# A change to a kernel

A Trainium2 kernel in raw Bass. Each change is traced through the code before it is run; then its result is given, and at the end why.

## The inputs

From the reference program:

~~~python
D_MODEL = 1024
BATCH = 1
SEQ = 1024
DEPTH = 2
DEC_BATCH = 8
DEC_SEQ = 1
PAST_LEN = 4096
PAGE_SIZE = 128
HEAD_DIM = 64
N_Q_HEADS = 8
N_KV_HEADS = 2
Q_PER_KV = N_Q_HEADS // N_KV_HEADS
ATTN_DIM = N_Q_HEADS * HEAD_DIM
KV_DIM = N_KV_HEADS * HEAD_DIM
CONV_GROUPS = 8
CONV_DIM = CONV_GROUPS * HEAD_DIM
MIX_DIM = ATTN_DIM + CONV_DIM
IN_DIM = ATTN_DIM + 2 * KV_DIM + 3 * CONV_DIM
WINDOW = 128
ATTN_BLOCK = 128
CONV_K = 3
ROPE_THETA = 10000.0
N_GROUPS = 4
EXPERTS_PER_GROUP = 8
N_EXPERTS = N_GROUPS * EXPERTS_PER_GROUP
TOP_K = 2
D_EXPERT = 512
MOE_BLOCK = 256
LN_EPS = 1e-5
DEEPNORM_ALPHA = (2 * DEPTH) ** 0.25
DEEPNORM_BETA = (8 * DEPTH) ** -0.25
kernel_name = 'hymba_swa_sinkconv_hmoe_step'
_drawn_inputs = setup_inputs
def setup_inputs(seed: int = 0) -> dict:
    key = jax.random.key(seed)
    ks = jax.random.split(key, 20)
    def nrm(k, shape, scale):
        return jax.random.normal(k, shape, jnp.float32) * scale
    buf = min(WINDOW, PAST_LEN)
    return {
        'x_prompt': nrm(ks[0], (BATCH, SEQ, D_MODEL), 1.0),
        'x_sample': nrm(ks[1], (DEC_BATCH, DEC_SEQ, D_MODEL), 1.0),
        'cache_k_win': nrm(ks[2], (DEPTH, DEC_BATCH, buf, N_KV_HEADS, HEAD_DIM), 1.0),
        'cache_v_win': nrm(ks[3], (DEPTH, DEC_BATCH, buf, N_KV_HEADS, HEAD_DIM), 1.0),
        'state_conv': nrm(ks[4], (DEPTH, DEC_BATCH, CONV_K - 1, CONV_DIM), 1.0),
        'w_in': nrm(ks[5], (DEPTH, D_MODEL, IN_DIM), D_MODEL ** -0.5),
        'w_o': nrm(ks[6], (DEPTH, MIX_DIM, D_MODEL), MIX_DIM ** -0.5 * DEEPNORM_BETA),
        'attn_sinks': nrm(ks[7], (DEPTH, N_Q_HEADS), 0.5),
        'conv_w': nrm(ks[8], (DEPTH, CONV_K, CONV_DIM), CONV_K ** -0.5),
        'ln1_g': 1.0 + nrm(ks[9], (DEPTH, D_MODEL), 0.02),
        'ln1_b': nrm(ks[10], (DEPTH, D_MODEL), 0.02),
        'w_router_group': nrm(ks[11], (DEPTH, D_MODEL, N_GROUPS), D_MODEL ** -0.5),
        'b_router_group': nrm(ks[12], (DEPTH, N_GROUPS), 0.01),
        'w_router_expert': nrm(ks[13], (DEPTH, D_MODEL, N_EXPERTS), D_MODEL ** -0.5),
        'b_router_expert': nrm(ks[14], (DEPTH, N_EXPERTS), 0.01),
        'w_gate': nrm(ks[15], (DEPTH, N_EXPERTS, D_MODEL, D_EXPERT), D_MODEL ** -0.5),
        'w_up': nrm(ks[16], (DEPTH, N_EXPERTS, D_MODEL, D_EXPERT), D_MODEL ** -0.5),
        'w_down': nrm(ks[17], (DEPTH, N_EXPERTS, D_EXPERT, D_MODEL), D_EXPERT ** -0.5 * DEEPNORM_BETA),
        'ln2_g': 1.0 + nrm(ks[18], (DEPTH, D_MODEL), 0.02),
        'ln2_b': nrm(ks[19], (DEPTH, D_MODEL), 0.02),
    }
def setup_inputs(seed=0):
    import zlib
    import numpy as np
    out = dict(_drawn_inputs(seed))
    spreads = {}
    factors = {'attn_sinks': 42.527, 'b_router_expert': 16.948, 'b_router_group': 8.0}
    for name, (base, spread) in spreads.items():
        noise = np.random.default_rng([zlib.crc32(name.encode()), seed]).standard_normal(out[name].shape)
        drawn = base * np.exp(spread * noise) if base else spread * noise
        out[name] = __import__('jax').numpy.asarray(drawn.astype(out[name].dtype))
    for name, factor in factors.items():
        out[name] = (out[name] * factor).astype(out[name].dtype)
    return out
~~~

## The kernel

This version passes the check below. Parts that the changes do not touch are left out, as marked.

~~~python
from contextlib import ExitStack, contextmanager
import numpy as np
import concourse.bass as bass
from concourse import mybir
F32 = mybir.dt.float32
I32 = mybir.dt.int32
ALU = mybir.AluOpType
ACT = mybir.ActivationFunctionType
AX = mybir.AxisListType
P = 128
DM = 1024
KD = DM // P
DEPTH = 2
SEQ = 1024
NS = 8
T = SEQ + NS
NB = SEQ // P
# ... lines 18 to 25 left out
CG = 4
NTILE = 6 + 3 * CG
CH = T // 3
NCH = 3
OVER = 22
FIRST = 2
WIDE = 18
NPAIR = NE - WIDE
NMID = FIRST + NPAIR
TAIL = NE - 6
TURNS3 = ((NE + 2) // 3, (NE + 1) // 3, NE // 3)
HALF = P // 2
QUART = P // 4
MID = HALF + QUART
FULL = FIRST + 2
EARLY_PAIRS = 6
NBLK = NE + OVER
ALPHA = (2 * DEPTH) ** 0.25
EPS = 1e-5
EPS2 = EPS / ALPHA ** 2
OVER_STEPS = 28
BIG = 1e30
BASE = 2
NONE = 4096
EARLY = NT - 2
# ... lines 51 to 57 stand in the diff
    def __init__(self, eng, sem, passed=None):
        self.eng, self.sem, self.base, self.n, self.passed = eng, sem, 0, 0, passed
    def mark(self, ins):
        ins.then_inc(self.sem, 1)
        self.n += 1
    def wait(self):
        self.eng.wait_ge(self.sem, self.base + self.n)
        if self.passed is not None:
            settle(self.eng, self.passed)
    def link(self, ins):
        self.mark(ins)
        self.wait()
    @contextmanager
    def loop(self, count, per):
        base, n = self.base, self.n
        if self.passed is not None:
            settle(self.eng, self.passed)
        with self.eng.Fori(0, count) as i:
            self.base, self.n = base + n + i * per, 0
            yield i
            assert self.n == per, self.n
        self.base, self.n = base, n + count * per
def build(nc, a):
    ctx = ExitStack()
    with ctx:
# ... lines 83 to 88 left out
        rows_of = a["ytok"].rearrange("k t d -> (k t) d")
        ident = sb("ident", [P, P])
# ... lines 91 to 95 left out
        masks = sb("masks", [P, 3, 2 * P])
        cosT = sb("cosT", [P, T])
        sinT = sb("sinT", [P, T])
# ... lines 99 to 103 left out
        sinks = sb("sinks", [P, DEPTH * NH])
        sinkc = sb("sinkc", [64, DEPTH])
        convw = sb("convw", [P, DEPTH, CG, 3])
        wr = sb("wr", [P, DEPTH, KD, NR])
        br = sb("br", [P, DEPTH, NR])
# ... lines 109 to 150 left out
        xT = at(0, KD, T)
        zT = at(8256, 6, T)
        gT = at(14448, CG, T)
        wring = at(18576, 3, DM)
        ztmp = at(21648, 3, T)
        rot = at(24744, 2, CH)
        cbuf, hbuf, bbuf = at(24400, T), at(25432, T), at(26464, T)
        u = at(27496, SEQ + 2)
        acc = at(28528, SEQ)
# ... lines 160 to 192 left out
        before = ws(288, NT, NE)
# ... lines 194 to 228 left out
        both_s = at(27496, DM, parts=2 * NS)
# ... lines 230 to 232 left out
        ps = ctx.enter_context(nc.psum_tensor("ps", [P, 8, 512], F32))
        s = {n: sem(n) for n in (
            "const_in", "init", "copied", "ident_in", "xt_mm", "xt_a", "x2_ready", "x2_out", "l2_stat", "l2_rstd", "l2_sum", "l2_mean", "l2_square",
            *(f"l2_in{t}" for t in range(NT)), *(f"l2_both{t}" for t in range(SUMMED, NT)), "l2_mm", "l2_used",
# ... lines 237 to 252 left out
        SIGNALS = {
            "sync": (
                "const_in", "copied", "ident_in", *(f"l2_in{t}" for t in range(NT)), "lnp_in", "ov_w", "small_out", "smp_in", "state_in", "w_in0",
# ... lines 256 to 278 left out
        def _(sp):
            raise_to_base(sp, "sync")
            consts = [
                (upper, a["c_upper"]), (iota, a["c_iota"]),
                (masks, a["c_masks"]), (cosT, a["c_cos"]), (sinT, a["c_sin"]), (rank_desc, a["c_desc"]),
# ... lines 284 to 287 left out
            for l in range(DEPTH):
# ... lines 289 to 293 left out
            def x_tile(t):
                sp.dma_start(xin[t][0:tile_rows(t)], a["x_all"][t * P:t * P + tile_rows(t), :]
                             ).then_inc(s[f"l2_in{t}"], 16)
# ... lines 297 to 300 left out
            sp.dma_start(ident[:], a["c_ident"]).then_inc(s["ident_in"], 16)
# ... lines 302 to 310 left out
            for l in range(DEPTH):
# ... lines 312 to 336 left out
                def x1_out(b, slot, rows, pos):
                    sp.wait_ge(s["x1_ready"], BASE + NT * l + pos + 1)
                    settle(sp, s["sp_passed"])
                    for k in range(2):
                        sp.dma_start(rows_of[ds(k * T + b * P, rows), :], x1[0:rows, slot]
# ... lines 342 to 355 left out
                sp.dma_start(a["o_kp"][l], zT[:, 0, SEQ - P:SEQ]).then_inc(s["small_out"], 16)
                sp.dma_start(a["o_vp"][l], zT[:, 5, SEQ - P:SEQ]).then_inc(s["small_out"], 16)
# ... lines 358 to 411 left out
                if l < DEPTH - 1:
# ... lines 413 to 415 left out
                        w_tile(c, slot, c * NCH)
                sp.wait_ge(s["rk_done"], BASE + l + 1)
                settle(sp, s["sp_passed"])
                with sp.If(sp.value_load(over[0:1, OVER:OVER + 1], min_val=0, max_val=OVER) > 0):
                    sp.wait_ge(s["dn_mm"], BASE + NE * (l + 1) + 2)
                    settle(sp, s["sp_passed"])
                    with sp.Fori(0, OVER) as o:
                        sp.wait_ge(s["ov_dn"], BASE + OVER * l + o)
                        settle(sp, s["sp_passed"])
                        e = sp.value_load(over[0:1, ds(o, 1)], min_val=0, max_val=NE - 1)
                        for dst, w in ((wg[2], "w_gate"), (wu[2], "w_up")):
                            sp.dma_start(dst, a[w][l, e].rearrange("(p k) f -> p k f", p=P)
                                         ).then_inc(s["ov_w"], 16)
                        sp.dma_start(wd[0], a["w_down"][l, e].rearrange("(p k) f -> p k f", p=P)
                                     ).then_inc(s["ov_w"], 16)
                with sp.Else():
                    sp.sem_inc(s["ov_w"], 48 * OVER)
                sp.wait_ge(s["ov_out"], BASE + OVER * (l + 1))
                settle(sp, s["sp_passed"])
                sp.wait_ge(s["sc_out0"], 16 * (NE // 2) * (l + 1))
                sp.wait_ge(s["sc_out1"], 16 * (NE // 2) * (l + 1))
                settle(sp, s["sp_passed"])
                def first_in(t):
                    sp.dma_start(xin[t][0:tile_rows(t)], rows_of[t * P:t * P + tile_rows(t), :]
# ... lines 440 to 453 stand in the diff
                        if 0 < t < SUMMED:
                            first_in(SUMMED + t - 1)
                else:
                    for t in range(NT):
                        both_in(t)
                for t in range(NT):
                    sp.wait_ge(s["x2_ready"], BASE + NT * (l + 1) + t + 1)
                    settle(sp, s["sp_passed"])
                    sp.dma_start(a["y_all"][l + 1, t * P:t * P + tile_rows(t), :], xin[t][0:tile_rows(t)]
                                 ).then_inc(s["x2_out"], 16)
                sp.wait_ge(s["x2_out"], BASE + 16 * NT * (l + 1))
                settle(sp, s["sp_passed"])
        @block.tensor
        def _(pe):
            raise_to_base(pe, "tensor")
            mm = nc.tensor.matmul
            tr = nc.tensor.transpose
            pe.sem_inc(s["proj_mm"], 6)
            pe.sem_inc(s["wo_mm"], 2)
            pe.sem_inc(s["gu_mm"], 6)
            pe.sem_inc(s["dn_mm"], 2)
# ... lines 475 to 483 stand in the diff
                for h in range(2):
                    bank, cols = 2 * (t % ring) + h, slice(h * 512, (h + 1) * 512)
                    if t == NB:
                        last = mm(ps[0:NS, bank, :], both8[:], both_s[:, cols], start=True, stop=True)
                    else:
                        mm(ps[0:HALF, bank, :], both[:], xin[t][:, cols], start=True, stop=True)
                        last = mm(ps[HALF:P, bank, :], both[:], second[t][:, cols], start=True, stop=True)
                last.then_inc(s["l2_mm"], 1)
            for l in range(DEPTH):
                def x_turned(t):
                    rows = P if t < NB else NS
                    bank = 4 + 2 * (t % 2) if l == 0 else 4
                    pe.wait_ge(s["x2_ready"], BASE + NT * l + t + 1)
                    pe.wait_ge(s["xt_a"], BASE + NT * l + t + (1 if l == 0 else 2))
                    if rows < P:
                        settle(pe, s["pe_passed"])
                    for k in range(KD):
                        last = tr(ps[:, bank + k // 4, (k % 4) * P:(k % 4) * P + rows],
                                  xin[t][0:rows, k * P:(k + 1) * P], ident[0:rows, 0:rows])
                    last.then_inc(s["xt_mm"], 1)
                def first_project(c, ch, needs):
                    i = NCH * ch + c
                    pe.wait_ge(s[f"w_in{c}"], BASE + 16 * (6 * l + 1))
                    bank = c if l == 0 else 6 + i % 2
                    pe.wait_ge(s["act_ev"], BASE + NTILE * NCH * l + 6 + max(i - (2 if l == 0 else 1), 0))
                    pe.wait_ge(s["xt_a"], BASE + NT * l + 2 + needs)
                    for k in range(KD):
                        last = mm(ps[:, bank, 0:CH], wring[:, c, k * P:(k + 1) * P],
                                  xT[:, k, ch * CH:(ch + 1) * CH], start=(k == 0), stop=(k == KD - 1))
                    last.then_inc(s["proj_mm"], 1)
# ... lines 514 to 519 stand in the diff
                        x_turned(TURNED_WITH[c, ch])
                    first_project(c, ch, (3, 6, 9)[ch])
                pe.wait_ge(s["const_in"], BASE + 16 * N_CONST)
                pe.wait_ge(s["init"], BASE + 5)
                def project(c, slot, half, turn):
                    pe.wait_ge(s[f"w_in{slot}"], BASE + 16 * (6 * l + turn + 1))
                    for ch in range(NCH):
                        pe.wait_ge(s["act_ev"], BASE + (l * NTILE + c) * NCH + ch + 1)
                        for k in range(KD):
                            last = mm(ps[:, 3 * half + ch, 0:CH], wring[:, slot, k * P:(k + 1) * P],
                                      xT[:, k, ch * CH:(ch + 1) * CH], start=(k == 0), stop=(k == KD - 1))
                        last.then_inc(s["proj_mm"], 1)
                for c in range(3, 6):
                    project(c, c % 3, c % 2, c // 3)
                def sample_scores():
                    pe.wait_ge(s["smp_q"], BASE + l + 1)
                    pe.wait_ge(s["smp_in"], BASE + 32 * (l + 1))
                    for b in range(NS):
                        last = mm(ps[0:64, 6, 0:P + 1], qz[:, b * 64:(b + 1) * 64], kTs[:, b, :],
                                  start=(b == 0), stop=(b == NS - 1))
                    last.then_inc(s["smp_s"], 1)
                def sample_probs():
                    pe.wait_ge(s["smp_p"], BASE + l + 1)
                    settle(pe, s["pe_passed"])
                    tr(ps[:, 7, 0:64], ssn[:, 0:P], ident[0:64, 0:64])
                    mm(ps[0:NS, 7, 64:128], sel8[:], diag, start=True, stop=True)
                    tr(ps[0:NS, 7, 128:256], zT[:, 5, SEQ:T], ident[:]).then_inc(s["smp_t"], 1)
                def sample_values():
                    pe.wait_ge(s["smp_pt"], BASE + l + 1)
                    for b in range(NS):
                        mm(ps[0:64, 7, 256:384], ptz[:, b * 64:(b + 1) * 64], vS[:, b, :], start=(b == 0), stop=False)
                    mm(ps[0:64, 7, 256:384], pnew, vnew, start=False, stop=True).then_inc(s["smp_o"], 1)
                def sample_turned():
                    pe.wait_ge(s["smp_sel"], BASE + l + 1)
                    settle(pe, s["pe_passed"])
                    tr(ps[0:64, 7, 384:448], osel, ident[0:64, 0:64]).then_inc(s["smp_ot"], 1)
                def first_values_transposed():
                    pe.wait_ge(s["smp_mix"], BASE + l + 1)
                    tr(ps[:, 6, 0:P], zT[:, 5, 0:P], ident[:]).then_inc(s["v_t"], 1)
                def first_scores(h):
# ... lines 560 to 562 left out
                    for j in range(QPK):
                        last = mm(ps[:, 6 + j // 2, (j % 2) * 256:(j % 2) * 256 + 256],
# ... lines 565 to 567 left out
                def first_probs_transposed(h):
                    pe.wait_ge(s["p_norm"], BASE + 2 * NB * l + h + 1)
                    for j in range(QPK):
                        for w in range(2):
                            last = tr(ps[:, 6 + j // 2, (j % 2) * 256 + w * P:(j % 2) * 256 + (w + 1) * P],
                                      sS0[:, j, w * P:(w + 1) * P], ident[:])
                    last.then_inc(s["pt_mm"], 1)
                def first_weighted_values(h):
                    pe.wait_ge(s["pt_ev"], BASE + 2 * NB * l + h + 1)
                    settle(pe, s["pe_passed"])
                    for w in range(2):
                        last = mm(ps[h * HD:(h + 1) * HD, 6, :].rearrange("p (j q) -> p j q", j=QPK),
# ... lines 580 to 595 left out
                def values_transposed(b, routed):
                    pe.wait_ge(s["lg_ev"], BASE + NT * l + routed)
                    tr(ps[:, 4, 0:P], zT[:, 5, block(b)], ident[:]).then_inc(s["v_t"], 1)
                def scores(b):
                    pe.wait_ge(s["pt_ev"], BASE + 2 * (NB * l + b))
                    for j in range(QPK):
                        for h in range(NKV):
                            last = mm(ps[:, 2 * h + j // 2, (j % 2) * 256:(j % 2) * 256 + 256],
# ... lines 604 to 608 left out
                def probs_transposed(b):
                    n = NB * l + b
                    for h in range(NKV):
                        pe.wait_ge(s["p_norm"], BASE + 2 * n + h + 1)
                        for j in range(QPK):
                            for w in range(2):
                                last = tr(ps[:, 2 * h + j // 2, (j % 2) * 256 + w * P:(j % 2) * 256 + (w + 1) * P],
                                          sS[:, h, j, w * P:(w + 1) * P], ident[:])
                        last.then_inc(s["pt_mm"], 1)
                def weighted_values(b):
# ... lines 619 to 623 left out
                    for w in range(2):
                        for h in range(NKV):
                            last = mm(ps[h * HD:(h + 1) * HD, 5, :].rearrange("p (j q) -> p j q", j=QPK),
# ... lines 627 to 629 left out
                def out_project(pos, rows, between=()):
# ... lines 631 to 634 left out
                    else:
                        mix = [mixS[:, k] for k in range(4)] + [gT[:, k, SEQ:T] for k in range(4)]
# ... lines 637 to 643 left out
                    if rows < P:
                        for k in range(KD):
                            for n in range(4):
                                last = mm(ps[32 * n:32 * n + rows, 5, 0:256], mix[k],
# ... lines 648 to 650 left out
                    for n in range(2):
                        if n == 1:
                            pe.wait_ge(s["x1t_d"], BASE + m)
                        for k in range(KD):
                            if n * KD + k in between:
                                between[n * KD + k]()
                            last = mm(ps[0:rows, 6 + n, :], mix[k], wo[:, k, n * 512:(n + 1) * 512],
                                      start=(k == 0), stop=(k == KD - 1))
                    last.then_inc(s["wo_mm"], 1)
                def first_out_project(part):
                    if part == 0:
                        pe.wait_ge(s["ot_ev"], BASE + NB * l + 1)
                    for n in range(2):
                        for k in range(4):
                            last = mm(ps[:, 6 + n, :], oT0[:, k] if part == 0 else gT[:, k, 0:P],
# ... lines 666 to 669 left out
                def sample_x1_transposed():
# ... lines 671 to 673 left out
                    for k in range(KD):
                        last = tr(ps[:, 4, 192 + k * NS:192 + (k + 1) * NS], x1[0:NS, 0, k * P:(k + 1) * P],
                                  ident[0:NS, 0:NS])
                    last.then_inc(s["x1t_mm"], 2)
                def x1_transposed(pos, slot, rows):
# ... lines 679 to 682 left out
                    for k in range(KD):
                        last = tr(ps[:, 6 + k // 4, (k % 4) * P:(k % 4) * P + rows],
                                  x1[0:rows, slot, k * P:(k + 1) * P], ident[0:rows, 0:rows])
                        if k % 4 == 3:
                            last.then_inc(s["x1t_mm"], 1)
                def route(pos, rows, staged):
# ... lines 689 to 693 left out
                    for k in range(KD):
                        last = mm(ps[0:rows, 4, P:P + NR], x1T[:, k, 0:rows], wr_l[k], start=(k == 0), stop=(k == KD - 1))
# ... lines 696 to 706 left out
                sample_x1_transposed()
                route(0, NS, 2)
                settle(pe, s["pe_passed"])
                for i in range(3):
                    for slot in range(2):
                        b = 2 * i + slot + 2
                        scores(b)
                        x1_transposed(b - 1, 1 - slot, P)
                        values_transposed(b, b - 1)
                        out_project(b, P)
                        probs_transposed(b)
                        route(b - 1, P, b + 1)
                        weighted_values(b)
                x1_transposed(7, 1, P)
                def ranks_within(part, bank, tiles):
                    pe.wait_ge(s["rk_m"], BASE + 2 * l + part + 1)
                    n = (tiles.stop - tiles.start) * NE
                    mm(ps[:, bank, 0:n], upper[:], M[:, tiles].rearrange("p t e -> p (t e)"), start=True, stop=False)
                    mm(ps[:, bank, 0:n], ones[:], before[:, tiles].rearrange("p t e -> p (t e)"), start=False, stop=True
                       ).then_inc(s["rk_c"], 1)
                def placed(part, tiles):
                    pe.wait_ge(s["rk_r"], BASE + 2 * l + part + 1)
                    for k in range(2):
                        for t in range(tiles.start, tiles.stop):
# ... lines 731 to 739 stand in the diff
                placed(0, early)
                keep_busy(5)
                x1_transposed(8, 0, P)
                keep_busy(2)
                route(8, P, NB)
                keep_busy(11)
                ranks_within(1, 2, late)
                pe.wait_ge(s["rk_total"], BASE + l + 1)
                mm(ps[:, 3, 0:NE], ones[:], total[:, 0], start=True, stop=True)
                mm(ps[0:64, 3, NE:NE + 1], total.rearrange("p a e -> p (a e)"), ones[:, 0:1], start=True, stop=True
                   ).then_inc(s["rk_count"], 1)
                placed(1, late)
                pe.wait_ge(s["rk_perm"], BASE + l + 1)
                settle(pe, s["pe_passed"])
                mm(ps[0:1, 3, 64:64 + NE], cols64[0:NE, 2:3], perm[0:NE, 0:NE], start=True, stop=True)
                mm(ps[:, 3, 96:96 + NE], ones[0:NE], dplace, start=True, stop=True).then_inc(s["rk_order"], 1)
                pe.wait_ge(s["rk_found"], BASE + l + 1)
                settle(pe, s["pe_passed"])
                tr(ps[0:64, 2, 128:256], found, ident[:]).then_inc(s["rk_turned"], 1)
                pe.wait_ge(s["rk_foundT"], BASE + l + 1)
                settle(pe, s["pe_passed"])
                mm(ps[:, 2, 256:320], foundT, perm, start=True, stop=True).then_inc(s["rk_ranked"], 1)
                keep_busy(7)
                pe.wait_ge(s["ranked_ready"], BASE + l + 1)
                settle(pe, s["pe_passed"])
                def gathered(e, slot, turn, rows):
# ... lines 766 to 771 left out
                    for k in range(KD):
                        last = tr(ps[:, k // 4, (k % 4) * P:(k % 4) * P + rows],
                                  xg_by_row[slot + 2 * (turn % 2)][0:rows, k],
                                  ident[0:rows, 0:rows])
                    last.then_inc(s["xg_mm"], 1)
                def gate_up(e, slot, slot3, turn3, rows, m):
                    def quarter():
# ... lines 779 to 781 left out
                        for k in range(KD):
                            for t, (w, q) in enumerate(((wu_half, 0), (wu_half, 1), (wg_half, 0), (wg_half, 1))):
                                last = mm(ps[QUART * t:QUART * (t + 1), 5, 0:256], xgT[:, slot, k, HALF:MID],
# ... lines 785 to 794 left out
                    for q in range(2):
                        if rows == P:
                            for w, at_c in ((wg_half, 0), (wu_half, 256)):
                                for k in range(KD):
                                    last = mm(ps[:, 2 + q, at_c:at_c + 256], xgT[:, slot, k], w[slot3][q][:, k],
                                              start=(k == 0), stop=(k == KD - 1))
                        else:
                            for k in range(KD):
                                mm(ps[HALF:P, 2 + q, 0:256], xgT[:, slot, k, 0:HALF], wg_half[slot3][q][:, k],
                                   start=(k == 0), stop=(k == KD - 1))
                                last = mm(ps[0:HALF, 2 + q, 0:256], xgT[:, slot, k, 0:HALF], wu_half[slot3][q][:, k],
# ... lines 806 to 809 left out
                def hidden_turned(e, q, rows, m):
                    n = NE * l + e
                    pe.wait_ge(s["ht_a" if q == 0 else "ht_d"], BASE + n)
                    if rows == MID and q == 0:
                        pe.wait_ge(s["hq_ready"], BASE + NMID * l + m)
                        settle(pe, s["pe_passed"])
                        for f in range(2):
                            tr(ps[:, 4, 256 + f * HALF:256 + (f + 1) * HALF], hidq_by_row[:, f],
                               ident[0:HALF, 0:HALF])
# ... lines 819 to 824 left out
                    for f in range(2 * q, 2 * q + 2):
                        last = tr(ps[:, 4 + q, (f % 2) * P:(f % 2) * P + live], hid_by_row[0:live, q, f % 2],
                                  ident[0:live, 0:live])
                    last.then_inc(s["ht_mm"], 1)
                def down(e, slot, turn, rows):
# ... lines 830 to 833 left out
                    if rows == P:
                        for h in range(2):
                            for f in range(FD):
                                if h == 0 and f == 2:
                                    pe.wait_ge(s["ht_d"], BASE + n + 1)
                                last = mm(ps[:, 6 + h, :], hT[:, f], wd[slot][:, f, h * 512:(h + 1) * 512],
                                          start=(f == 0), stop=(f == FD - 1))
                    else:
                        for f in range(FD):
                            if f == 2:
                                pe.wait_ge(s["ht_d"], BASE + n + 1)
                            mm(ps[0:HALF, 6, :], hT[:, f, 0:HALF], wd[slot][:, f, 0:512],
                               start=(f == 0), stop=(f == FD - 1))
                            last = mm(ps[HALF:P, 7, :], hT[:, f, 0:HALF], wd[slot][:, f, 512:DM],
                                      start=(f == 0), stop=(f == FD - 1))
                        if rows == MID:
                            for f in range(FD):
                                for t in range(4):
                                    last = mm(ps[QUART * t:QUART * (t + 1), 5, 0:256], hT[:, f, HALF:MID],
# ... lines 853 to 904 left out
                with pe.If(pe.value_load(over[0:1, OVER:OVER + 1], min_val=0, max_val=OVER) > 0):
                    pe.wait_ge(s["ov_m"], BASE + l + 1)
                    settle(pe, s["pe_passed"])
                    for i in range(2 * NT):
                        last = mm(ps[:, 0, 0:2 * OVER], over_slot[:, i], over_block[:, i].rearrange("p q n -> p (q n)"),
# ... lines 910 to 912 left out
                    settle(pe, s["pe_passed"])
                    pe.wait_ge(s["y_d"], BASE + NE * (l + 1))
                    settle(pe, s["pe_passed"])
                    with pe.Fori(0, OVER) as o:
                        n = OVER * l + o
                        pe.wait_ge(s["ov_xin"], BASE + n + 1)
                        for k in range(KD):
                            last = tr(ps[:, k // 4, (k % 4) * P:(k % 4 + 1) * P], xg_by_row[0][:, k], ident[:])
                        last.then_inc(s["ov_xt"], 1)
                        pe.wait_ge(s["ov_xa"], BASE + n + 1)
                        pe.wait_ge(s["ov_w"], BASE + 48 * (n + 1))
                        for f in range(FD):
                            for w, bank in ((wg, 2), (wu, 4)):
                                for k in range(KD):
                                    last = mm(ps[:, bank, f * P:(f + 1) * P], w[2].rearrange("p k (c f) -> p k f c", f=FD)[:, k, f],
                                              xgT[:, 0, k], start=(k == 0), stop=(k == KD - 1))
                        last.then_inc(s["ov_gu"], 1)
                        pe.wait_ge(s["ov_h"], BASE + n + 1)
                        for h in range(2):
                            for f in range(FD):
                                last = mm(ps[:, 6 + h, :], hT[:, f], wd[0][:, f, h * 512:(h + 1) * 512],
                                          start=(f == 0), stop=(f == FD - 1))
                        last.then_inc(s["ov_dn"], 1)
                with pe.Else():
                    pe.sem_inc(s["ov_inv"], 1)
# ... lines 938 to 945 stand in the diff
            act.sem_inc(s["xt_a"], 2)
            act.sem_inc(s["act_ev"], 6)
            for l in range(DEPTH):
                def evict(c, half, dst):
                    for ch in range(NCH):
                        n = (l * NTILE + c) * NCH + ch
                        act.wait_ge(s["proj_mm"], BASE + n + 1 + 6)
                        nc.scalar.copy(dst[:, ch * CH:(ch + 1) * CH], ps[:, 3 * half + ch, 0:CH]
                                       ).then_inc(s["act_ev"], 1)
                def x_evict(t):
                    rows = P if t < NB else NS
                    bank = 4 + 2 * (t % 2) if l == 0 else 4
                    act.wait_ge(s["xt_mm"], BASE + NT * l + t + 1)
                    nc.scalar.copy(xT[:, :, t * P:t * P + rows],
                                   ps[:, bank:bank + 2, :].rearrange("p a (k t) -> p (a k) t", k=4)[:, :, 0:rows]
                                   ).then_inc(s["xt_a"], 1)
                for t in range(3):
                    x_evict(t)
                for i, (c, ch) in enumerate(FIRST3):
                    if (c, ch) in TURNED_WITH:
                        x_evict(TURNED_WITH[c, ch])
                    act.wait_ge(s["proj_mm"], BASE + NTILE * NCH * l + i + 1 + 6)
                    nc.scalar.copy(ztmp[:, c, ch * CH:(ch + 1) * CH], ps[:, c if l == 0 else 6 + i % 2, 0:CH]
                                   ).then_inc(s["act_ev"], 1)
                act.wait_ge(s["rot_used"], BASE + 15 * l + 9)
# ... lines 971 to 1088 left out
                    ht_evict(e + 1, second)
                    if then:
                        xg_evict(e + 2, 0, then)
                xg_evict(0, 0, MID)
                pair(0, 1, MID, MID, MID)
                for i in range(EARLY_PAIRS):
                    pair(2 * i + 2, FIRST + i + 1, MID, HALF, P)
                pair(2 * EARLY_PAIRS + 2, 0, P, P, P)
                for e in range(2 * EARLY_PAIRS + 4, TAIL, 2):
                    pair(e, e // 2 + 1, MID, HALF, P)
                for e in range(TAIL, NE):
                    silu(e, (MID, HALF)[e % 2], e // 2 + 1)
                    if e < NE - 1:
                        xg_evict(e + 1, (e + 1) % 2, (HALF, MID)[e % 2])
                    ht_evict(e, (MID, HALF)[e % 2])
                with act.If(act.value_load(over[0:1, OVER:OVER + 1], min_val=0, max_val=OVER) > 0):
                    with act.Fori(0, OVER) as o:
                        n = OVER * l + o
                        act.wait_ge(s["ov_xt"], BASE + n + 1)
                        nc.scalar.copy(xgT[:, 0].rearrange("p k t -> p (k t)"),
                                       ps[:, 0:2, :].rearrange("p a b -> p (a b)")).then_inc(s["ov_xa"], 1)
                        act.wait_ge(s["ov_gu"], BASE + n + 1)
                        nc.scalar.activation(sg, ps[:, 2, :], ACT.Silu
                                             ).then_inc(s["ov_silu"], 1)
                with act.Else():
# ... lines 1114 to 1120 stand in the diff
                    act.wait_ge(s["x2_ready"], BASE + NT * l + NT + max(t - 3, 0))
                    act.wait_ge(s["l2_sum"], BASE + t - 1)
                    nc.scalar.activation(passed_over[r, 0], summed(t, r), ACT.Copy, accum_out=sums[r, t % 4, 0:1]
                                         ).then_inc(s["l2_sum"], 1)
                def mean2(t):
                    r = slice(0, P if t < NB else NS)
                    act.wait_ge(s["l2_sum"], BASE + t)
                    nc.scalar.mul(sums[r, t % 4, 1:2], sums[r, t % 4, 0:1], -1.0 / DM).then_inc(s["l2_mean"], 1)
                def squared2(t):
                    r = slice(0, P if t < NB else NS)
                    act.wait_ge(s["l2_mean"], BASE + t)
                    act.wait_ge(s["l2_square"], BASE + t - 1)
                    nc.scalar.activation(passed_over[r, 1], summed(t, r), ACT.Square, bias=sums[r, t % 4, 1:2],
                                         accum_out=sums[r, t % 4, 2:3]).then_inc(s["l2_square"], 1)
                if l == DEPTH - 1:
                    added2(1)
                    mean2(1)
                    for t in range(2, NT):
                        added2(t)
                        squared2(t - 1)
                        mean2(t)
                    squared2(NT - 1)
        @block.vector
        def _(dve):
# ... lines 1145 to 1152 left out
            for t in range(NT):
                dve.wait_ge(s[f"l2_in{t}"], BASE + 16)
# ... lines 1155 to 1158 left out
            for k in range(2):
                step.mark(v.tensor_scalar(token[:, k, 1:NT], tokens1[:, 0:NB], float(k * T - 1 - NONE), None, ALU.add))
                step.mark(v.tensor_scalar(token[:, k, 0:1], tokens1[:, NB:NT], float(k * T - 1 - NONE), None, ALU.add))
            step.mark(v.tensor_tensor(both[:], ident[:, 0:HALF], ident[:, HALF:P], ALU.add))
            step.mark(v.tensor_tensor(both8[:], ident[0:2 * NS, 0:NS], ident[0:2 * NS, NS:2 * NS], ALU.add))
            step.mark(v.tensor_scalar(bias_row[:], rank_desc[:], NE - FIRST + 0.5, 1e6, ALU.is_gt, ALU.mult))
            for h in range(2):
                step.mark(v.tensor_tensor(perm[:, h * NE:(h + 1) * NE], ident[0:64, h * NE:(h + 1) * NE],
# ... lines 1167 to 1170 left out
            step.mark(v.tensor_reduce(cols64[:, 1:2], ident[0:64, NE:64], AX.X, ALU.add))
# ... lines 1172 to 1183 left out
            for l in range(DEPTH):
# ... lines 1185 to 1207 left out
                def sample_weights():
# ... lines 1209 to 1212 left out
                    v.tensor_scalar(diag, ident[0:64, 0:64], ssn[:, P:P + 1], None, ALU.mult).then_inc(s["smp_p"], 1)
# ... lines 1214 to 1227 left out
                def convolved(g):
# ... lines 1229 to 1231 left out
                    step.mark(v.tensor_tensor(u[:, 2:SEQ + 2], cbuf[:, 0:SEQ], hbuf[:, 0:SEQ], ALU.mult))
                    step.link(v.tensor_tensor(sug[:, :, 2], cbuf[:, SEQ:T], hbuf[:, SEQ:T], ALU.mult))
                    step.mark(v.tensor_copy(upo[:, g, :], u[:, SEQ:SEQ + 2]))
                    accs = hbuf[:, SEQ:T]
                    step.mark(v.tensor_scalar(acc, u[:, 0:SEQ], cw[0], None, ALU.mult))
                    step.link(v.tensor_scalar(accs, sug[:, :, 0], cw[0], None, ALU.mult))
                    step.mark(v.scalar_tensor_tensor(acc, u[:, 1:SEQ + 1], cw[1], acc, ALU.mult, ALU.add))
                    step.link(v.scalar_tensor_tensor(accs, sug[:, :, 1], cw[1], accs, ALU.mult, ALU.add))
                    step.mark(v.scalar_tensor_tensor(acc, u[:, 2:SEQ + 2], cw[2], acc, ALU.mult, ALU.add))
                    step.link(v.scalar_tensor_tensor(accs, sug[:, :, 2], cw[2], accs, ALU.mult, ALU.add))
                    v.tensor_tensor(gT[:, g, 0:SEQ], acc, bbuf[:, 0:SEQ], ALU.mult)
                    v.tensor_tensor(gT[:, g, SEQ:T], accs, bbuf[:, SEQ:T], ALU.mult).then_inc(s["conv_done"], 1)
# ... lines 1244 to 1248 left out
                def largest(b, h, mask, S, bank):
                    dve.wait_ge(s["s_mm"], BASE + 2 * (NB * l + b) + h + 1)
                    step.link(v.scalar_tensor_tensor(
                        S, ps[:, bank:bank + 2, :].rearrange("p a (c k) -> p (a c) k", c=2), HD ** -0.5,
                        masks[:, mask:mask + 1, :].broadcast_to([P, QPK, 2 * P]), ALU.mult, ALU.add))
# ... lines 1254 to 1395 left out
                def placed(tiles, part, bank):
# ... lines 1397 to 1406 left out
                    tt(pick, ps[:, bank, 0:n * NE].rearrange("p (t e) -> p t e", t=n).unsqueeze(1).broadcast_to([P, 2, n, NE]),
# ... lines 1408 to 1441 left out
                step.mark(v.tensor_scalar(dplace, ident[0:NE, 0:NE], kcol[0:NE, 1:2], None, ALU.mult))
# ... lines 1443 to 1447 left out
                def residual_rows(where):
                    ts(first_row[:, where], place_of[:, where], T - 0.5, None, ALU.is_lt)
# ... lines 1450 to 1455 left out
                step.mark(v.tensor_scalar(first_row[:, 0:FIRST], place_of[:, 0:FIRST], T - 0.5, None, ALU.is_lt))
# ... lines 1457 to 1604 left out
                    dve.wait_ge(s["ov_inv"], BASE + l + 1)
                    settle(dve, s["dve_passed"])
                    ts(gates[:, NE:NBLK], ps[:, 0, OVER:2 * OVER], 1.0 / ALPHA, None, ALU.mult)
                    as_rows(slice(NE, NBLK), ps[:, 0, 0:OVER])
                    residual_rows(slice(NE, NBLK))
                    dve.sem_inc(s["ov_idx"], 1)
                    settle(dve, s["dve_passed"])
                    with dve.Fori(0, OVER) as o:
                        n = OVER * l + o
                        dve.wait_ge(s["ov_silu"], BASE + n + 1)
                        v.tensor_tensor(hT.rearrange("p f t -> p (f t)"), ps[:, 4, :], sg, ALU.mult).then_inc(s["ov_h"], 1)
                        dve.wait_ge(s["ov_dn"], BASE + n + 1)
                        v.tensor_scalar(ys[:, 0], ps[:, 6:8, :].rearrange("p a b -> p (a b)"),
                                        gates[:, ds(o + NE, 1)], None, ALU.mult).then_inc(s["ov_y"], 1)
                        dve.wait_ge(s["ov_y"], BASE + 2 * n + 1)
                        v.scalar_tensor_tensor(ys[:, 0], xg[0], first_row[:, ds(o + NE, 1)], ys[:, 0],
                                               ALU.mult, ALU.add).then_inc(s["ov_y"], 1)
                with dve.Else():
                    dve.sem_inc(s["dve_step"], OVER_STEPS)
                    dve.sem_inc(s["ov_m"], 1)
                    dve.sem_inc(s["ov_idx"], 1)
                    dve.sem_inc(s["ov_h"], OVER)
                    dve.sem_inc(s["ov_y"], 2 * OVER)
                def on_tensor(t):
                    return l == DEPTH - 1 or t < SUMMED
# ... lines 1630 to 1636 stand in the diff
                        dve.wait_ge(s["l2_mm"], BASE + SUMMED * l + t + 1)
                    else:
                        dve.wait_ge(s[f"l2_both{t}"], 16 * (l + 1))
                    dve.wait_ge(s["l2_stat"], BASE + NT * l + p)
                    for h in range(2):
                        step.mark(v.bn_stats(stat[r, 6 * h:6 * h + 6], summed(t, r)[:, h * 512:(h + 1) * 512]))
                    step.wait()
                    settle(dve, s["dve_passed"])
                    v.bn_aggr(mv[r, p % 2], stat[r]).then_inc(s["l2_stat"], 1)
                def shifted2(t, r, p):
                    if l < DEPTH - 1 or p == 0:
                        dve.wait_ge(s["l2_stat"], BASE + NT * l + p + 1)
                        shift, by = mv[r, p % 2, 0:1], ALU.subtract
                    else:
                        dve.wait_ge(s["l2_square"], BASE + p)
                        shift, by = sums[r, p % 4, 1:2], ALU.add
                    v.scalar_tensor_tensor(xin[t][r], summed(t, r), shift, lnp[r, 2], by, ALU.mult
                                           ).then_inc(s["l2_used"], 1)
                def scaled2(t, r, p):
                    dve.wait_ge(s["l2_used"], BASE + NT * l + p + 1)
                    dve.wait_ge(s["l2_rstd"], BASE + NT * l + p + 1)
                    v.scalar_tensor_tensor(xin[t][r], xin[t][r], rstd[r, p % 2, 0:1], lnp[r, 3], ALU.mult, ALU.add
                                           ).then_inc(s["x2_ready"], 1)
                rows_at = [slice(0, P if t < NB else NS) for t in range(NT)]
                statistics2(0, rows_at[0], 0)
                if l < DEPTH - 1:
# ... lines 1663 to 1678 left out
        def _(pool):
# ... lines 1680 to 1684 left out
            for l in range(DEPTH):
# ... lines 1686 to 1698 left out
                step.mark(g.tensor_copy(kTs[:, :, P], zT[:, 0, SEQ:T]))
                step.link(g.memset(qz, 0.0))
                for h in range(NKV):
                    ins = g.tensor_copy(
                        qz[h * HD:(h + 1) * HD].rearrange("p (b x) -> p b x", b=NS)[:, :, h * QPK:(h + 1) * QPK],
                        zT[h * HD:(h + 1) * HD, 1:5, SEQ:T].rearrange("p j b -> p b j"))
# ... lines 1705 to 1716 left out
                def gather(e, slot, col, rows):
# ... lines 1718 to 1720 left out
                    g.indirect_dma_start(out=xg[slot + 2 * (e // 2 % 2)][0:rows], out_offset=None, in_=rows_of,
                                         in_offset=bass.IndirectOffsetOnAxis(ap=gidx[0:rows, col:col + 1], axis=0),
                                         bounds_check=2 * T - 1, oob_is_err=False).then_inc(s[f"xg_in{slot}"], 16)
                def scatter(e, slot, turn, col, rows):
# ... lines 1725 to 1731 left out
                    g.indirect_dma_start(out=rows_of,
                                         out_offset=bass.IndirectOffsetOnAxis(ap=gidx[0:rows, col:col + 1], axis=0),
                                         in_=ys[0:rows, slot], in_offset=None,
                                         bounds_check=2 * T - 1, oob_is_err=False).then_inc(s[f"sc_out{slot}"], 16)
# ... lines 1736 to 1772 left out
                with pool.If(pool.value_load(over[0:1, OVER:OVER + 1], min_val=0, max_val=OVER) > 0):
# ... lines 1774 to 1779 left out
                    before = pool.value_load(over[0:1, OVER + 1:OVER + 2], min_val=0, max_val=DEPTH - 1)
                    with pool.Fori(0, OVER) as o:
# ... lines 1782 to 1789 left out
                        g.indirect_dma_start(out=xg[0], out_offset=None, in_=rows_of,
                                             in_offset=bass.IndirectOffsetOnAxis(ap=gcol[:, 0:1], axis=0),
                                             bounds_check=2 * T - 1, oob_is_err=False).then_inc(s["ov_x"], 16)
# ... lines 1793 to 1796 left out
                        g.indirect_dma_start(out=rows_of,
                                             out_offset=bass.IndirectOffsetOnAxis(ap=scol[:, 0:1], axis=0),
                                             in_=ys[:, 0], in_offset=None,
                                             bounds_check=2 * T - 1, oob_is_err=False).then_inc(s["ov_sc"], 16)
# ... lines 1801 to 1806 left out
                def inverse2(p, rows):
                    r = slice(0, rows)
                    if l < DEPTH - 1 or p == 0:
# ... lines 1810 to 1819 left out
                def second_added(t):
                    rows = P if t < NB else NS
                    pool.wait_ge(s[f"l2_in{t}"], BASE + rows_in(l + 1, t))
                    settle(pool, s["pool_passed"])
                    g.dma_start(xin[t][0:rows], rows_of[T + t * P:T + t * P + rows, :], accum_op=ALU.add
                                ).then_inc(s[f"l2_both{t}"], 16)
                for p in range(NT):
                    inverse2(p, P if p < NB else NS)
                    if l < DEPTH - 1 and p + SUMMED < NT:
                        second_added(p + SUMMED)
def kernel(**inputs):
# ... lines 1831 to 1834 left out
    L = DEPTH
# ... lines 1836 to 1845 left out
    pos = _np.concatenate([_np.arange(SEQ), _np.full(NS, PAST)]).astype(f32)
# ... lines 1847 to 1856 left out
    masks = _np.stack([_np.concatenate(m, 1) for m in ((cur, none), (cur, prev), (prev, cur))], 1)
    tok = _np.arange(NT)[None, :] * P + _np.arange(P)[:, None]
    arrays = {
        "x_all": _np.concatenate([f["x_prompt"].reshape(SEQ, DM), f["x_sample"].reshape(NS, DM)]),
# ... lines 1861 to 1863 left out
        "sinkc": _np.tile(f["attn_sinks"], (1, NS)).T,
# ... lines 1865 to 1876 left out
        "c_masks": masks.astype(f32),
# ... lines 1878 to 1881 left out
        "c_valid": (tok < T).astype(f32),
# ... lines 1883 to 1885 left out
    outs = {
        "y_all": (L + 1, T, DM), "o_kp": (L, P, P), "o_vp": (L, P, P), "o_ks": (L, P, NS, P),
# ... lines 1888 to 1891 left out
    for name, v in arrays.items():
        feed[f"in_{name}"] = v = _np.ascontiguousarray(v)
        aps[name] = nc.dram_tensor(f"in_{name}", v.shape, mybir.dt.from_np(v.dtype), kind="ExternalInput").ap()
    for name, shape in outs.items():
        aps[name] = nc.dram_tensor(f"out_{name}", shape, F32, kind="ExternalOutput").ap()
    aps["xs1"] = nc.dram_tensor("xs1", (T, DM), F32).ap()
    aps["ytok"] = nc.dram_tensor("ytok", (2, T, DM), F32).ap()
# ... lines 1899 to 1904 left out
    return (
        y[:SEQ].reshape(1, SEQ, DM), y[SEQ:].reshape(NS, 1, DM), windows(o["o_kp"]), windows(o["o_vp"]),
# ... lines 1907 to 1911 left out
~~~

## The check

Each version is built for the chip and then run in the instruction-level simulator with its race detector on. The run must end, and the outputs must be finite and agree with the reference within bounds. A version can fail by a data race, a semaphore race, a deadlock, NaN or inf, wrong values, a read of memory that it has not written, or a refusal by the build. The simulator fills memory that was never written with NaN and refuses most reads of bytes that still belong to an earlier tile. The race detector takes semaphore waits and drains, with what follows from them, as order. Queue order serves between TensorE's matmuls and transposes, except in the row-tile case below; on another engine it does not order a compute instruction's write after an earlier compute instruction's read, whatever the distance. It also counts as data races, when nothing orders them, two engines on one PSUM bank and 32-partition quadrant, reads included; two matmuls from different row tiles of one tiling mode into one bank and quadrant; and two Pool instructions in which different Q7 cores both read or both write the same 16 partitions, the cores being counted from each operand's start partition. A wait on an engine's compute instruction covers its earlier compute instructions. Most reads of SBUF or PSUM bytes last written under another tensor's name are refused, padding included.

## Change 1, to the kernel above

~~~diff
--- before.py
+++ after.py
@@ -51,7 +51,7 @@
 PAST = 4096
 SUMMED = 5
 def rows_in(l, t):
-    return 16 + (64 if t < SUMMED else 16) * l
+    return 16 + (32 if t < SUMMED else 16) * l
 def settle(eng, passed):
     eng.sem_inc(passed, 1)
 class Steps:
@@ -440,14 +440,12 @@
                                  ).then_inc(s[f"l2_in{t}"], 16)
                 def both_in(t):
                     if t == NB:
-                        for k in range(2):
-                            sp.dma_start(both_s[k * NS:(k + 1) * NS], a["ytok"][k, SEQ:T, :]
-                                         ).then_inc(s[f"l2_in{t}"], 16)
+                        sp.dma_start(both_s.rearrange("(k p) d -> k p d", k=2), a["ytok"][:, SEQ:T, :]
+                                     ).then_inc(s[f"l2_in{t}"], 16)
                         return
                     for tile, r0 in ((xin[t], t * P), (second[t], t * P + HALF)):
-                        for k in range(2):
-                            sp.dma_start(tile[k * HALF:(k + 1) * HALF], a["ytok"][k, r0:r0 + HALF, :]
-                                         ).then_inc(s[f"l2_in{t}"], 16)
+                        sp.dma_start(tile.rearrange("(k p) d -> k p d", k=2), a["ytok"][:, r0:r0 + HALF, :]
+                                     ).then_inc(s[f"l2_in{t}"], 16)
                 if l < DEPTH - 1:
                     for t in range(SUMMED):
                         both_in(t)
@@ -475,9 +473,12 @@
             pe.sem_inc(s["xg_mm"], 2)
             pe.wait_ge(s["ident_in"], BASE + 16)
             settle(pe, s["pe_passed"])
+            def keep_busy(n, bank=5):
+                for _ in range(n):
+                    mm(ps[:, bank, 0:256], ident[:], masks[:, 0, :], start=True, stop=True)
             def outputs_summed(l, t):
-                ring = 4 if l == DEPTH - 1 else 2
-                pe.wait_ge(s[f"l2_in{t}"], BASE + rows_in(l, t) + (64 if t < NB else 32))
+                ring = 3 if l == DEPTH - 1 else 2
+                pe.wait_ge(s[f"l2_in{t}"], BASE + rows_in(l, t) + (32 if t < NB else 16))
                 if t >= ring:
                     pe.wait_ge(s["l2_used"], BASE + NT * l + t - ring + 1)
                 settle(pe, s["pe_passed"])
@@ -514,6 +515,7 @@
                 for t in range(3):
                     if l > 0:
                         outputs_summed(l - 1, t + 2)
+                        keep_busy(1, 7)
                     x_turned(t)
                 for c, ch in FIRST3:
                     if (c, ch) in TURNED_WITH:
@@ -731,9 +733,6 @@
                             last = mm(ps[:, 1, 0:2 * NE], slot_of[:, k, t], block_of[:, k, t].rearrange("p q e -> p (q e)"),
                                       start=(part == 0 and k == 0 and t == 0), stop=(part == 1 and k == 1 and t == NT - 1))
                     last.then_inc(s["rk_inv"], 1)
-                def keep_busy(n):
-                    for _ in range(n):
-                        mm(ps[:, 5, 0:256], ident[:], masks[:, 0, :], start=True, stop=True)
                 early, late = slice(0, EARLY), slice(EARLY, NT)
                 out_project(8, P, ((11, lambda: ranks_within(0, 0, early)),))
                 route(7, P, NB)
@@ -938,8 +937,10 @@
                     pe.sem_inc(s["ov_xt"], OVER)
                     pe.sem_inc(s["ov_gu"], OVER)
                     pe.sem_inc(s["ov_dn"], OVER)
+                keep_busy(24, 7)
                 for t in range(2 if l < DEPTH - 1 else NT):
                     outputs_summed(l, t)
+                    keep_busy(1, 7)
         @block.scalar
         def _(act):
             raise_to_base(act, "scalar")
@@ -1114,7 +1115,7 @@
                     act.sem_inc(s["ov_xa"], OVER)
                     act.sem_inc(s["ov_silu"], OVER)
                 def summed(t, r):
-                    return ps[r, 2 * (t % 4):2 * (t % 4) + 2, :].rearrange("p a b -> p (a b)")
+                    return ps[r, 2 * (t % 3):2 * (t % 3) + 2, :].rearrange("p a b -> p (a b)")
                 def added2(t):
                     r = slice(0, P if t < NB else NS)
                     act.wait_ge(s["l2_mm"], BASE + SUMMED * l + t + 1)
@@ -1630,7 +1631,7 @@
                 def summed(t, r):
                     if not on_tensor(t):
                         return xin[t][r]
-                    ring = 4 if l == DEPTH - 1 else 2
+                    ring = 3 if l == DEPTH - 1 else 2
                     return ps[r, 2 * (t % ring):2 * (t % ring) + 2, :].rearrange("p a b -> p (a b)")
                 def statistics2(t, r, p):
                     if on_tensor(t):
~~~

### Trace

1. The diff, in order.
   - `rows_in`: the step per layer for `t < SUMMED` falls from 64 to 32 on `l2_in{t}`.
   - `both_in`: pairs of DMAs become one each, with a destination viewed as `"(k p) d -> k p d"`. It touches `both_s`, `xin[t]`, `second[t]` and `l2_in{t}`.
   - `keep_busy(n, bank=5)` moves up to the head of the tensor block.
   - `outputs_summed`: the ring of the last layer goes from 4 to 3, and the added wait from 64/32 to 32/16.
   - The head of layer 1 gains `keep_busy(1, 7)` after each `outputs_summed(l - 1, t + 2)`.
   - The old `keep_busy` definition is removed.
   - The layer's end gains `keep_busy(24, 7)` before `outputs_summed` and `keep_busy(1, 7)` after each call.
   - ScalarE's `summed` uses `t % 3`, and VectorE's `summed` uses ring 3 in the last layer.

2. Do the semaphore counts agree? For `t = 0`, the `x_all` load gives 16. Layer 0's `both_in` issues two DMAs, one for `xin[t]` and one for `second[t]`, giving 32. The wait is `rows_in(0, 0) + 32 = 16 + 32 = 48`. For layer 1 the wait is 48 + 32 = 80, and the increments are 16 + 32 + 32 = 80.
   For `t = 5`, layer 0 brings 16 through `first_in`, and layer 1 brings 32. The wait at `l = 1` is 16 + 16 + 32 = 64, and the sum is 64. For `t = 8` it is 32 + 16 = 48, with one DMA of 16. `second_added` waits on `rows_in(1, t) = 32` for `t >= 5`, which is unchanged. All the waits need full counts, with BASE on both sides.

3. Do the new ring numbers agree? In layer 1, tile `t` uses banks `2 * (t % 3)` and the next one, so 0 to 5. Tile 3 returns to banks 0 and 1 and waits for `l2_used` of at least BASE + NT + 1, which is `shifted2` of tile 0. Tile 8 uses banks 4 and 5 and waits for tile 5's `shifted2`.
   ScalarE also reads those banks in `added2` and `squared2`. `shifted2` for `p > 0` waits on `l2_square` at BASE + p, after the square of that tile, and `squared2` comes behind that tile's sum. Tile 0 is read by VectorE alone, because ScalarE starts at `added2(1)`. PE, ScalarE and VectorE all address the same banks, so ring 3 holds together.

4. Is the moved `keep_busy` sound for its old callers? Calls such as `keep_busy(5)` keep bank 5 by default and read `ident` and `masks` as before. For the new callers, `ident` and `masks` were loaded much earlier, and `const_in` is waited for in layer 0 before `project`. Operands are 128 by 128 and 128 by 256, within one bank, so they are legal.

5. What about `keep_busy(1, 7)` at the head of layer 1? `outputs_summed(0, 2..4)` uses ring 2, banks 0 to 3. `x_turned` at `l = 1` uses banks 4 and 5. `first_project` puts its results in `6 + i % 2`, but only after all three of these calls. In the last layer's closing loop the sums occupy banks 0 to 5, so bank 7 is free of them. These single calls follow `outputs_summed`, whose `l2_in` wait comes after SP has waited for `sc_out0` and `sc_out1`, and those scatters need the `ys` that VectorE made from banks 6 and 7. That chain, with SP's wait on `ov_out` for the overflow trips, orders bank 7 for them.

6. Does the same chain cover `keep_busy(24, 7)`? It stands before `outputs_summed(l, 0)`, so before that `l2_in` wait. What PE has waited for at that point must come from the lines above it.
   Take the overflow branch first. In the last trip, `o = 21`, PE waits for `ov_h`, writes `ps[:, 6 + h, :]` for `h = 0, 1` and increments `ov_dn`. VectorE then waits on `ov_dn` and runs `v.tensor_scalar(ys[:, 0], ps[:, 6:8, :]...)`, a read of bank 7 on all four quadrants. After `ov_dn` the loop ends, and PE goes on to `keep_busy(24, 7)`. It waits for nothing that VectorE's read raises: `ov_y` is not among PE's waits in this branch.

7. Now the other branch. `pe.Else()` only does `sem_inc` on `ov_inv`, `ov_xt`, `ov_gu` and `ov_dn`, and has no wait. The last expert's `down` writes `ps[HALF:P, 7, :]` (or bank 7 whole for `rows == P`), and VectorE evacuates it before `y_d` rises. The wait `pe.wait_ge(s["y_d"], BASE + NE * (l + 1))` stands inside the `If` only. The lines closing the expert loop are left out, so a wait hidden there cannot be excluded; the explicit `y_d` wait in the `If` suggests there is none.

8. Could PE queue order help? It orders PE's own writes to bank 7 against each other, not against VectorE's read. The old code began with `outputs_summed(l, 0)`, which took the `l2_in` wait before any PSUM write. The 24 matmuls write columns 0 to 255 of bank 7 on 128 partitions directly after the final `down`, while VectorE is only being released by that `down`. The Trainium skill's PSUM page states that a TensorE write and a VectorE access to one bank and quadrant collide, and the hardware does not arbitrate. Besides that, the columns being read are overwritten.

9. The merged DMA remains. Its SBUF side has dim 0 of `k`, two steps of 64 rows, and dim 1 of `p`, 64 steps of one row. The skill's DMA page says that a non-leading dim stepping whole partitions builds and runs but mis-addresses, since the partition comes from dim 0 alone. That would fill partitions 0 and 64 only and run beyond the row. Whether the simulator follows this or the flat reading is not settled by the printed lines. It is a second danger, and it is met later, since these loads come after the scatters.

10. Weighing: counts, ring and operands close. The unguarded bank 7 write after the last `down` is certain in the overflow branch and very likely in the other, and it comes before the merged loads matter, in layer 0 already. The forecast is a data race between TensorE's `keep_busy(24, 7)` and VectorE's read of banks 6 and 7, with wrong values from the merged loads as the lesser alternative.

Verdict before the run: it fails with a data race (chance of passing: 10 in 100).

### Result

The version was refused by the build.

~~~text
AssertionError: Cannot rearrange SBTensorHandle or PSumTensorHandle across different partitions
  line 1900, in kernel: build(nc, aps)
  line 278, in build: @block.sync
  line 451, in _: both_in(t)
  line 447, in both_in: sp.dma_start(tile.rearrange("(k p) d -> k p d", k=2), a["ytok"][:, r0:r0 + HALF, :]
~~~

## Trying a fix

The build refuses `tile.rearrange("(k p) d -> k p d", k=2)` at line 447, called from `both_in(t)` at line 451: dim 0 of `tile`, the 128 partitions, would become two dims, and a tensor handle cannot be split so. Step 9 distrusted this view for its addressing, not for a refusal. `both_s.rearrange` makes the same split. The change's merging of each pair of loads set it off. The blocking needs one DMA per partition block, as the two halves in `ytok` are T rows apart. Each DMA adds 16, so a summed tile gets 64 a layer and tile 8 gets 32; the counts must follow. Steps 6 to 8 leave a hidden race: `keep_busy(24, 7)` needs VectorE's reads of bank 7 finished, so PE must wait for `y_d` and, for the overflow trips, `ov_y`.

~~~diff
--- before.py
+++ after.py
@@ -52,5 +52,5 @@
 SUMMED = 5
 def rows_in(l, t):
-    return 16 + (32 if t < SUMMED else 16) * l
+    return 16 + (64 if t < SUMMED else 16) * l
 def settle(eng, passed):
     eng.sem_inc(passed, 1)
@@ -441,10 +441,12 @@
                 def both_in(t):
                     if t == NB:
-                        sp.dma_start(both_s.rearrange("(k p) d -> k p d", k=2), a["ytok"][:, SEQ:T, :]
-                                     ).then_inc(s[f"l2_in{t}"], 16)
+                        for k in range(2):
+                            sp.dma_start(both_s[k * NS:(k + 1) * NS], a["ytok"][k, SEQ:T, :]
+                                         ).then_inc(s[f"l2_in{t}"], 16)
                         return
                     for tile, r0 in ((xin[t], t * P), (second[t], t * P + HALF)):
-                        sp.dma_start(tile.rearrange("(k p) d -> k p d", k=2), a["ytok"][:, r0:r0 + HALF, :]
-                                     ).then_inc(s[f"l2_in{t}"], 16)
+                        for k in range(2):
+                            sp.dma_start(tile[k * HALF:(k + 1) * HALF], a["ytok"][k, r0:r0 + HALF, :]
+                                         ).then_inc(s[f"l2_in{t}"], 16)
                 if l < DEPTH - 1:
                     for t in range(SUMMED):
@@ -479,5 +481,5 @@
             def outputs_summed(l, t):
                 ring = 3 if l == DEPTH - 1 else 2
-                pe.wait_ge(s[f"l2_in{t}"], BASE + rows_in(l, t) + (32 if t < NB else 16))
+                pe.wait_ge(s[f"l2_in{t}"], BASE + rows_in(l, t) + (64 if t < NB else 32))
                 if t >= ring:
                     pe.wait_ge(s["l2_used"], BASE + NT * l + t - ring + 1)
@@ -938,4 +940,7 @@
                     pe.sem_inc(s["ov_gu"], OVER)
                     pe.sem_inc(s["ov_dn"], OVER)
+                pe.wait_ge(s["y_d"], BASE + NE * (l + 1))
+                pe.wait_ge(s["ov_y"], BASE + 2 * OVER * (l + 1))
+                settle(pe, s["pe_passed"])
                 keep_busy(24, 7)
                 for t in range(2 if l < DEPTH - 1 else NT):
~~~

Separate loads slice partitions without splitting them, and 16 + 64 = 80 matches the four increments after the first load. `VectorE` raises `ov_y` by 2 * OVER in either branch, so both new waits are reachable, and their sources need nothing from PE's later lines. The kept parts, ring 3 and the filler matmuls, close by the printed order. The risk lies in left-out lines: another reader of bank 7, or a semaphore race on the two new waits. Chance of passing: 80 in 100.

The patched version passed the check.

The run confirms that the split loads build and that their counts agree. It was not run on a chip. The fault is cured, but the merging of the loads is given up. "The blocking needs one DMA per partition block" is too strong: passing `tile` and `both_s` unsplit, with the blocking on the DRAM side alone, may be another mend. Whether the build takes operands of unlike shapes is open. The waits before `keep_busy(24, 7)` were not tested alone; outside the overflow branch their need rests on left-out lines.

## Why change 1 failed

The rule comes from the message: a rearrange on an SBUF tensor handle may not cross partitions, and this call would turn dim 0 of the handle into two dims. The build stopped at line 447, so whether it would also refuse `both_s.rearrange` is not shown. The Trainium skill's DMA page says that such a destination "builds and runs but mis-addresses". The page speaks of an access pattern that has been built, while the message refuses the `rearrange` call that would make one; both mark the view as wrong. Before the change, `tile[k * HALF:(k + 1) * HALF]` took plain partition ranges and needed no split.

On a chip. The build refuses this version, so no program exists and nothing reaches a chip.

The trace in hindsight. Step 9 reached the line but treated "builds and runs" as settled, and asked only how the simulator would address it. Whether the builder accepts the view was not asked. Step 9 also called the danger "met later, since these loads come after the scatters", and step 10 ranked it as "the lesser alternative" behind the forecast data race. That is execution order; a refusal is met before any instruction runs, so it precedes every race.

Steps 6 to 8 suspected `keep_busy(24, 7)`. No run shows this race, because the failing version was never built and the patched version puts waits on `y_d` and `ov_y` before those matmuls. The printed overflow branch supports the suspicion, but whether the checked inputs take that branch was not established. In the other branch it rests on lines left out.

The counts of step 2 recount correctly for the merged loads: 48, 80, 64 and 48.

To carry over. When a change merges DMAs by rearranging an SBUF destination, check whether the pattern splits the partition axis: that can be refused at build, ahead of any race. Rank a possible build refusal before faults that need a run.
